# A change to a kernel

A Trainium2 kernel in raw Bass. Each change is traced through the code before it is run; then its result is given, and at the end why.

## The inputs

From the reference program:

~~~python
D_MODEL = 2048
BATCH = 1
SEQ = 512
DEPTH = 1
HEAD_DIM = 128
ATTN_HEADS = 8
ATTN_KV_HEADS = 2
ATTN_WIDTH = ATTN_HEADS * HEAD_DIM
KV_WIDTH = ATTN_KV_HEADS * HEAD_DIM
DN_HEADS = 8
DN_KEY_DIM = 128
DN_VAL_DIM = 128
DN_KEY_WIDTH = DN_HEADS * DN_KEY_DIM
DN_VAL_WIDTH = DN_HEADS * DN_VAL_DIM
MIX_WIDTH = ATTN_WIDTH + DN_VAL_WIDTH
N_DIR = 2
DN_QKV_WIDTH = 2 * DN_KEY_WIDTH + DN_VAL_WIDTH
IN_WIDTH = ATTN_WIDTH + 2 * KV_WIDTH + DN_QKV_WIDTH + DN_VAL_WIDTH + 2 * N_DIR * DN_HEADS
SHORT_CONV = 3
FFN_CONV = 3
D_FF = 5632
GRID_W = 64
ROPE_THETA = 10000.0
Q_BLOCK = 128
DN_CHUNK = 64
NORM_EPS = 1e-6
N_MOD = 6
kernel_name = "hymba_axial_gqa_gated_deltanet_convffn_adaln"
_drawn_inputs = setup_inputs
def setup_inputs(seed: int = 0) -> dict:
    key = jax.random.key(seed)
    ks = jax.random.split(key, 17)
    f32 = jnp.float32
    nrm = lambda k_, shape, s: jax.random.normal(k_, shape, f32) * s
    x = jax.random.normal(ks[0], (BATCH, SEQ, D_MODEL), f32)
    c = jax.random.normal(ks[1], (BATCH, D_MODEL), f32)
    w_ada = nrm(ks[2], (DEPTH, D_MODEL, N_MOD * D_MODEL), D_MODEL ** -0.5)
    b_ada = nrm(ks[3], (DEPTH, N_MOD * D_MODEL), 0.02)
    w_in = nrm(ks[4], (DEPTH, D_MODEL, IN_WIDTH), D_MODEL ** -0.5)
    attn_q_norm = 1.0 + nrm(ks[5], (DEPTH, HEAD_DIM), 0.02)
    attn_k_norm = 1.0 + nrm(ks[6], (DEPTH, HEAD_DIM), 0.02)
    dn_conv_w = nrm(ks[7], (DEPTH, SHORT_CONV, DN_QKV_WIDTH), SHORT_CONV ** -0.5)
    dn_A_log = jnp.log(jax.random.uniform(ks[8], (DEPTH, N_DIR, DN_HEADS), f32, 1.0, 16.0))
    dt = jnp.exp(jax.random.uniform(ks[9], (DEPTH, N_DIR, DN_HEADS), f32,
                                    float(np.log(1e-3)), float(np.log(1e-1))))
    dn_dt_bias = dt + jnp.log(-jnp.expm1(-dt))
    dn_norm_w = 1.0 + nrm(ks[10], (DEPTH, DN_VAL_DIM), 0.02)
    w_out = nrm(ks[11], (DEPTH, MIX_WIDTH, D_MODEL), MIX_WIDTH ** -0.5)
    w_up = nrm(ks[12], (DEPTH, D_MODEL, 2 * D_FF), D_MODEL ** -0.5)
    w_ffn_conv = nrm(ks[13], (DEPTH, FFN_CONV, 2 * D_FF), FFN_CONV ** -0.5)
    b_ffn_conv = nrm(ks[14], (DEPTH, 2 * D_FF), 0.02)
    w_down = nrm(ks[15], (DEPTH, D_FF, D_MODEL), D_FF ** -0.5)
    final_norm = 1.0 + nrm(ks[16], (D_MODEL,), 0.02)
    return {"x": x, "c": c, "w_ada": w_ada, "b_ada": b_ada, "w_in": w_in,
            "attn_q_norm": attn_q_norm, "attn_k_norm": attn_k_norm, "dn_conv_w": dn_conv_w,
            "dn_A_log": dn_A_log, "dn_dt_bias": dn_dt_bias, "dn_norm_w": dn_norm_w,
            "w_out": w_out, "w_up": w_up, "w_ffn_conv": w_ffn_conv, "b_ffn_conv": b_ffn_conv,
            "w_down": w_down, "final_norm": final_norm}
def setup_inputs(seed=0):
    import zlib
    import numpy as np
    out = dict(_drawn_inputs(seed))
    spreads = {}
    factors = {'attn_q_norm': 8.0,
     'attn_k_norm': 8.0,
     'dn_norm_w': 7.012,
     'b_ffn_conv': 4.912,
     'final_norm': 2.906}
    for name, (base, spread) in spreads.items():
        noise = np.random.default_rng([zlib.crc32(name.encode()), seed]).standard_normal(out[name].shape)
        drawn = base * np.exp(spread * noise) if base else spread * noise
        out[name] = __import__('jax').numpy.asarray(drawn.astype(out[name].dtype))
    for name, factor in factors.items():
        out[name] = (out[name] * factor).astype(out[name].dtype)
    return out
~~~

## The kernel

This version passes the check below. Parts that the changes do not touch are left out, as marked.

~~~python
from contextlib import ExitStack
import concourse.bass as bass
from concourse import mybir
ALU = mybir.AluOpType
ACT = mybir.ActivationFunctionType
AX = mybir.AxisListType
F32 = mybir.dt.float32
F32R = mybir.dt.float32r
BF16 = mybir.dt.bfloat16
P = 128
S = 512
DM = 2048
KT = DM // P
NB = S // P
HEADS = 8
KV_HEADS = 2
DFF = 5632
FT = DFF // P
CHUNKS = 4
FC = FT // CHUNKS
EPS = 1e-6
LOG_EXP = "natural_log_exp_and_others"
BIG = 1e30
UK = 8
# ... lines 25 to 29 left out
C_ID, C_ONE, C_EPS, C_ROT = 0, 128, 256, 258
# ... lines 31 to 41 left out
V_CONV = 115
V_FCONV = V_CONV + 72
V_FB = V_FCONV + 264
V_N = V_FB + 88
# ... lines 46 to 55 left out
    for d, (upto, after) in enumerate(((p <= f, p > f), (p >= f, p < f))):
# ... lines 57 to 78 left out
        self.sem, self.per = sem, per
    def after(self, i, k=None):
        return self.sem, i * self.per + (self.per if k is None else k)
def build(nc, A, out):
    ctx = ExitStack()
    with ctx:
        def sb(name, shape, dt=F32, where=ctx):
            return where.enter_context(nc.sbuf_tensor(name, shape, dt))
        def sem(name):
            return ctx.enter_context(nc.semaphore(name))
        def signal(name, per=1):
            return Signal(sem(name), per)
        act_hi = sb("act_hi", [P, KT, S], F32R)
# ... lines 92 to 96 left out
        act_lo = sb("act_lo", [P, KT, S], F32R)
        raw = [sb(f"raw{i}", [P, UK, P]) for i in range(2)]
        w_hi = [sb(f"w_hi{i}", [P, UK, P], F32R) for i in range(2)]
        w_lo = [sb(f"w_lo{i}", [P, UK, P], F32R) for i in range(2)]
        cst = sb("cst_sb", [P, C_N])
        col = sb("col", [P, V_N])
# ... lines 103 to 165 left out
        mh_hi = sb("mh_hi", [P, FC, S], F32R, mlp)
        mh_lo = sb("mh_lo", [P, FC, S], F32R, mlp)
        rstd = sb("rstd", [P, S], F32, mlp)
        gp = sb("gp", [P, 2, S + 2], F32, mlp)
        sb("after_gp", [P, 120], F32, mlp)
        cv = sb("cv", [P, 2, S], F32, mlp)
        prod = sb("prod", [P, S], F32, mlp)
        hn2 = sb("hn2", [P, 2, S], F32, mlp)
        hT = sb("hT", [P, KT, S], F32, mlp)
        sqacc = sb("sqacc", [P, S], F32, mlp)
        sq = sb("sq", [P, S], F32, mlp)
# ... lines 177 to 183 left out
        mhf_hi = mh_hi[:].rearrange("p t n -> p (t n)")
        mhf_lo = mh_lo[:].rearrange("p t n -> p (t n)")
        pw = [ctx.enter_context(nc.psum_tensor(f"pw{i}", [P, S], F32)) for i in range(2)]
        pdt = ctx.enter_context(nc.psum_tensor("pd", [P, 6, S], F32))
        pd = [pdt[:, i, :] for i in range(6)]
# ... lines 189 to 194 left out
        first_bank = [pw[0][:], pw[1][:], pd[0], pd[1], pd[2], pd[3]]
        summed_rows = [k for k in range(KT) if k not in TURNED_ROWS]
        def first_steps(j, k):
            return len(summed_rows) * j + summed_rows.index(k) + 1
        def first_turns(j, k):
            return len(TURNED_ROWS) * j + TURNED_ROWS.index(k) + 1
# ... lines 201 to 211 left out
        ones = cst[:, C_ONE:C_ONE + P]
# ... lines 213 to 215 left out
        w_in, w_out, w_up, w_down = A["w_in"][0], A["w_out"][0], A["w_up"][0], A["w_down"][0]
        HEAD0 = 8
        OUT0 = HEAD0 + 10 * HEADS
        MLP0 = OUT0 + 2 * KT
        MLP_PER = 4 * FC + 2 * KT
        raw_in = [sem(f"raw_in{i}") for i in range(2)]
        hi_made = signal("hi_made")
        lo_made = signal("lo_made")
        unit_used = signal("unit_used")
        tile_taken = signal("tile_taken")
        out_taken = signal("out_taken")
        up_taken = signal("up_taken")
        consts_in, x_loaded, rows_in, c_in = sem("consts_in"), sem("x_loaded"), sem("rows_in"), sem("c_in")
# ... lines 229 to 235 stand in the diff
        first_sum, first_out = signal("first_sum"), signal("first_out")
        ada_step = signal("ada_step", KT)
        ada_sum = signal("ada_sum")
        ada_out = signal("ada_out")
        block = ctx.enter_context(nc.Block())
        conv_step = signal("conv_step", 9)
        gcur_made = signal("gcur_made")
        gu_made = signal("gu_made", 2)
# ... lines 244 to 313 left out
        sq_made, sq_added = signal("sq_made", KT), signal("sq_added", KT)
        ssum, rstd_step, scale2_made = signal("ssum"), signal("rstd_step", 2), signal("scale2_made")
        sqacc_step = signal("sqacc_step")
        h2_step, h2_hi, h2_lo = signal("h2_step", KT), signal("h2_hi", KT), signal("h2_lo", KT)
        sqacc_again = signal("sqacc_again")
        fconv_step = signal("fconv_step", 6)
        fsilu, fprod = signal("fsilu"), signal("fprod")
        mh_hi_made, mh_lo_made = signal("mh_hi_made"), signal("mh_lo_made")
# ... lines 322 to 324 left out
        TAPS = 3
        @block.sync
        def _(sp):
            sp.dma_start(cst[:, 0:C_FIRST], A["shape_constants"][:, 0:C_FIRST]).then_inc(consts_in, 16)
            sp.dma_start(rows[0:16, 5, :], A["c"].rearrange("o (n p) -> (o n) p", p=P)).then_inc(c_in, 16)
            for b in range(NB):
                sp.dma_start(x_in[:, b, :], A["x"][0, b * P:(b + 1) * P, :]).then_inc(x_loaded, 16)
            sp.dma_start(cst[:, C_FIRST:C_N], A["shape_constants"][:, C_FIRST:C_N]).then_inc(more_in, 16)
            sp.dma_start(wba, w_in[:, COL_BA:COL_BA + 32].rearrange("(k p) n -> p k n", p=P)).then_inc(ba_in, 16)
            def load(slot, u, src, n_k, first=False):
                if not first:
                    sp.wait_ge(lo_made.sem, u - 1)
                sp.dma_start(raw[slot][:, 0:n_k, :], src.rearrange("(k p) n -> p k n", p=P)).then_inc(raw_in[slot], 16)
            def tile(u, w, column, first=False):
                for j in range(2):
                    load(j, u + j, w[j * UK * P:(j + 1) * UK * P, bass.ds(column, P)], UK, first)
            def first_unit(u):
                rows_of = lambda k0, k1: w_in[k0 * P:k1 * P, :]
                if u >= 9 and u % 3 != 1:
                    k0 = 12 if u == 9 else 14
                    src, dst = rows_of(k0, k0 + 2)[:, COL_KA:COL_KA + 4 * P], raw[u % 2][:].rearrange("p (k t) n -> p k (t n)", t=4)
                elif u < 9 and u % 3 < 2:
                    c0 = (COL_KA, COL_VA)[u % 3]
                    src, dst = rows_of(4 * (u // 3), 4 * (u // 3) + 4)[:, c0:c0 + 2 * P], \
                        raw[u % 2][:].rearrange("p (k t) n -> p k (t n)", t=2)
                else:
                    src, dst = rows_of(4 * (u // 3), 4 * (u // 3) + 4), None
                if u >= 2:
                    sp.wait_ge(lo_made.sem, u - 1)
                if dst is not None:
                    sp.dma_start(dst, src.rearrange("(k p) n -> p k n", p=P)).then_inc(raw_in[u % 2], 16)
                    return
                by_tile = raw[u % 2][:].rearrange("p (k t) n -> p k t n", t=2)
                for t, (c0, landed) in enumerate(((COL_K, raw_in[u % 2]), (COL_Q, q_in))):
                    sp.dma_start(by_tile[:, :, t, :], src[:, c0:c0 + P].rearrange("(k p) n -> p k n", p=P)).then_inc(landed, 16)
            for u in range(12):
                first_unit(u)
            for t, c0 in ((2, COL_V), (3, COL_QA), (4, COL_Z)):
                tile(HEAD0 + 2 * t, w_in, c0)
            with sp.Fori(2, HEADS + 1) as after:
                for t, c0 in enumerate((COL_K, COL_Q, COL_V, COL_QA, COL_Z)):
                    tile(HEAD0 - 10 + 10 * after + 2 * t, w_in, after * P + (c0 - P))
            out_rows = w_out.rearrange("(k g p) n -> g p k n", g=2, p=P)
            for g in range(2):
                with sp.Fori(0, KT // 2) as i:
# ... lines 370 to 383 stand in the diff
            for b in range(NB):
                for i, scaled in enumerate((scaled_v, scaled_a)):
                    sp.wait_ge(scaled.sem, b + 1)
                    sp.dma_start(out[0, b * P:(b + 1) * P, i * half:(i + 1) * half], otok[:, b, i * half:(i + 1) * half]) \
                        .then_inc(stored, 16)
            sp.wait_ge(stored, 2 * 16 * NB)
        def at(t, i, width=S):
            return t[:, bass.ds(i * width, width)]
        @block.gpsimd
        def _(pool):
            for j, (k0, k1) in enumerate(PIECES):
                for k in range(KT):
                    slot, landed, _ = first_slot(j, k)
# ... lines 397 to 402 left out
                    pool.dma_start(slot.rearrange("p (s n) -> p s n", s=2), rows_k[:, :, k0 * P:k1 * P]).then_inc(landed, 16)
# ... lines 404 to 406 left out
            def ada_load(h, k, first=False):
                if not (first and k < 2):
                    pool.wait_ge(ada_step.sem, h * KT + k - 1)
                pool.dma_start(ada_w[k % 2][:], A["w_ada"][0, k * P:(k + 1) * P, bass.ds((4 + h) * ADA_W, ADA_W)]) \
                    .then_inc(ada_in[k % 2], 16)
            def head(h, first=False):
                loads = {0: (2,), 1: (3,), 2: (4,), 3: (5, 6), 4: (7, 8), 5: (9, 10), 6: (11, 12, 13, 14, 15)}
                ada_load(h, 0, first)
                ada_load(h, 1, first)
                for n in range(LEVELS):
# ... lines 417 to 423 left out
                    nc.gpsimd.tensor_tensor(LTm, CT, mask, ALU.mult).then_inc(lm_made.sem, 1)
# ... lines 425 to 436 left out
        def _(act):
# ... lines 438 to 450 left out
            def split(q, slot, ahead=True):
                act.wait_ge(raw_in[slot], 16 * (q + 1))
                if ahead:
                    act.wait_ge(unit_used.sem, 2 * q + slot - 1)
                nc.scalar.activation(w_hi[slot][:], raw[slot][:], ACT.Copy).then_inc(hi_made.sem, 1)
            def evacuate(h, t, first=False):
                act.wait_ge(unit_used.sem, HEAD0 + 10 * h + 2 * t + 2)
# ... lines 458 to 463 left out
                nc.scalar.activation(dst, pw[t % 2][:], ACT.Copy).then_inc(tile_taken.sem, 1)
            act.wait_ge(*c_sum.after(0))
            nc.scalar.activation(cond[:], pd[3][:, 0:KT], ACT.Silu).then_inc(cond_made.sem, 1)
            nc.scalar.preload_act_table_set(LOG_EXP)
            act.wait_ge(*gate_row_sum.after(0))
            nc.scalar.activation(gates[:, 0, :], pd[2][:, 0:16], ACT.Copy).then_inc(gates_made.sem, 1)
# ... lines 470 to 477 left out
            nc.scalar.activation(nrm[:, 1, :], nrm[:, 0, :], ACT.Ln, scale=1.0 / DM, bias=eps1).then_inc(x_rstd.sem, 1)
# ... lines 479 to 486 left out
            for m in range(KT):
                act.wait_ge(*xt_sum.after(0, m + 1))
                nc.scalar.activation(x_feat[:, m, :], pd[m % 4], ACT.Copy).then_inc(x_turned.sem, 1)
# ... lines 490 to 492 left out
            for j, (k0, k1) in enumerate(PIECES):
                act.wait_ge(*first_out.after(j))
                for m in range(k0, k1):
                    nc.scalar.activation(act_hi[:, m, :], x_feat[:, m, :], ACT.Identity, scale=mod[:, 16 + m:17 + m],
                                         bias=mod[:, m:m + 1]).then_inc(hn_hi.sem, 1)
                    if m >= 2:
                        act.wait_ge(*hn_lo.after(0, m - 1))
                    nc.scalar.activation(hn_tmp[m % 2], x_feat[:, m, :], ACT.Identity, scale=mod[:, 16 + m:17 + m],
                                         bias=mod[:, m:m + 1]).then_inc(hn_full.sem, 1)
# ... lines 502 to 556 left out
            def head(h, first=False, out=False):
# ... lines 558 to 573 left out
                nc.scalar.activation(sqa, at(mixedf, h), ACT.Square).then_inc(sq_done.sem, 1)
                nc.scalar.activation(at(mixedf, HEADS + h), at(mixedf, HEADS + h), ACT.Silu).then_inc(silu_done.sem, 1)
                for part in (0, 1, 2):
                    act.wait_ge(*conv_step.after(h, 3 * (part + 1)))
                    nc.scalar.activation(act3[:, part, :], act3[:, part, :], ACT.Silu).then_inc(silu_done.sem, 1)
                    if part < 2:
                        act.wait_ge(*silu_done.after(h, part + 2))
                        nc.scalar.activation(tmp[:, part, :], act3[:, part, :], ACT.Square).then_inc(sq_done.sem, 1)
# ... lines 582 to 587 left out
                for i, (bank, scale, eps) in enumerate(((3, 1.0, eps1), (5, float(P), eps128), (2, 1.0 / P, eps1))):
                    act.wait_ge(*ss_sum.after(h, i + 1))
                    nc.scalar.activation(rstds[i], pd[bank], ACT.Ln, scale=scale, bias=eps).then_inc(ln_done.sem, 1)
# ... lines 591 to 600 left out
                for i, (to, bank) in enumerate(((ktf, pd[2]), (vtf, pd[0]))):
                    act.wait_ge(*tr_sum.after(h, i + 1))
                    nc.scalar.activation(to, bank, ACT.Copy).then_inc(tok_done.sem, 1)
# ... lines 604 to 607 left out
                def turned(b):
                    act.wait_ge(*pt_sum.after(h, b + 1))
                    nc.scalar.activation(PT[:, :, b * P:(b + 1) * P], blocks(pd[0]), ACT.Copy).then_inc(pt_taken.sem, 1)
                def level(n):
# ... lines 612 to 617 left out
                    nc.scalar.activation(Zf, zb, ACT.Copy).then_inc(z_taken.sem, 1)
# ... lines 619 to 642 left out
                nc.scalar.activation(two(TT), pd23, ACT.Copy).then_inc(tt_taken.sem, 1)
                def new_value(c):
                    nc.scalar.activation(vh[:, 0, :], pd[0][:, c * P:(c + 1) * P], ACT.Copy).then_inc(vf_made.sem, 1)
# ... lines 646 to 648 left out
                nc.scalar.activation(two(WT[:]), pd23, ACT.Copy).then_inc(wt_taken.sem, 1)
# ... lines 650 to 660 left out
                nc.scalar.activation(tmp[:, 1, :], pd[2], ACT.Ln, scale=1.0 / P, bias=eps1).then_inc(onorm.sem, 1)
                act.wait_ge(*onorm.after(h, 2))
                nc.scalar.activation(tmp[:, 1, :], tmp[:, 1, :], ACT.Exp, scale=-0.5).then_inc(onorm.sem, 1)
            head(0, first=True)
            with act.Fori(1, HEADS - 1) as h:
# ... lines 666 to 671 left out
            for m in range(10, KT):
                split((OUT0 + m + 1) // 2, (m + 1) % 2)
                for t in range(3 * (m - 10), min(3 * (m - 9), KT)):
                    act.wait_ge(*x2_sum.after(0, t + 1))
                    nc.scalar.activation(hT[:, t, :], pd[t % 6], ACT.Copy).then_inc(x2_taken.sem, 1)
                take_sum(m)
            def square(m):
                act.wait_ge(out_taken.sem, m + 1)
# ... lines 680 to 689 stand in the diff
                act.wait_ge(*rstd_step.after(i, 1))
                nc.scalar.activation(rstd[:], rstd[:], ACT.Exp, scale=-0.5).then_inc(rstd_step.sem, 1)
            inverse_rms(0)
            act.wait_ge(out_taken.sem, KT)
            nc.scalar.activation(gp[:, :, 0:1], cst[:, C_ZERO:C_ZERO + 2].unsqueeze(2), ACT.Copy).then_inc(up_taken.sem, 1)
            nc.scalar.activation(gp[:, :, S + 1:S + 2], cst[:, C_ZERO:C_ZERO + 2].unsqueeze(2), ACT.Copy).then_inc(up_taken.sem, 1)
            for m in range(KT):
# ... lines 697 to 705 stand in the diff
                        act.wait_ge(unit_used.sem, 2 * pair + 2 * part + 2)
                        act.wait_ge(fconv_step.sem, 6 * n + 3 * part + 3)
                        nc.scalar.activation(gp[:, part, 1:S + 1], pw[part][:], ACT.Copy).then_inc(up_taken.sem, 1)
                    split(pair + 1, 0)
                    up(0)
                    split(pair + 1, 1)
                    act.wait_ge(fconv_step.sem, 6 * n + 9)
                    nc.scalar.activation(cv[:, 0, :], cv[:, 0, :], ACT.Silu).then_inc(fsilu.sem, 1)
                    split(pair + 2, 0)
                    up(1)
                    split(pair + 2, 1)
                    act.wait_ge(*fprod.after(n))
                    act.wait_ge(unit_used.sem, 2 * base)
                    nc.scalar.activation(at(mhf_hi, f), prod[:], ACT.Copy).then_inc(mh_hi_made.sem, 1)
                def down(m, j=None):
                    split(base + 2 * FC + m + 1, 0)
# ... lines 722 to 732 stand in the diff
                        for j in range(2):
                            down(2 * i + j, j)
                else:
                    with act.Fori(0, KT) as m:
                        down(m)
            def turned(m, j):
# ... lines 739 to 745 stand in the diff
                turned(KT - 2 + j, j)
            act.wait_ge(*ssum.after(1))
            nc.scalar.activation(nrm[:, 1, :], pd[0][:, 0:NB], ACT.Ln, scale=1.0 / DM, bias=eps1).then_inc(rstd_step.sem, 1)
            act.wait_ge(*rstd_step.after(1, 1))
            nc.scalar.activation(nrm[:, 2, :], nrm[:, 1, :], ACT.Exp, scale=-0.5).then_inc(rstd_step.sem, 1)
            act.wait_ge(*rstd_step.after(1))
            act.wait_ge(fin_taken.sem, KT)
            for b in range(NB):
# ... lines 754 to 756 left out
        def _(dve):
            V = nc.vector
            def low(q, slot):
                dve.wait_ge(hi_made.sem, 2 * q + slot + 1)
                V.tensor_tensor(w_lo[slot][:], raw[slot][:], w_hi[slot][:].bitcast(F32), ALU.subtract).then_inc(lo_made.sem, 1)
            def first_add(j, k):
                acc = first_accumulator(j)
                n = first_steps(j, k)
                w, landed, value = first_slot(j, k)
                dve.wait_ge(landed, value)
                if k == 0:
# ... lines 768 to 771 left out
                    V.tensor_scalar(acc, w, cond[:, k:k + 1], None, ALU.mult).then_inc(first_step.sem, 1)
                else:
                    dve.wait_ge(first_step.sem, n - 1)
                    V.scalar_tensor_tensor(acc, w, cond[:, k:k + 1], acc, ALU.mult, ALU.add).then_inc(first_step.sem, 1)
            def first_columns(j):
# ... lines 777 to 779 left out
                V.tensor_tensor(mod[:, k0:k1], pd[5][:, 0:n], col[:, V_BADA + k0:V_BADA + k1], ALU.add)
                V.scalar_tensor_tensor(mod[:, 16 + k0:16 + k1], pd[5][:, n:2 * n], 1.0, col[:, V_BADA + 16 + k0:V_BADA + 16 + k1],
                                       ALU.add, ALU.add).then_inc(first_out.sem, 1)
            def ada_one(h, k):
                w = ada_w[k % 2][:]
                dve.wait_ge(ada_in[k % 2], 16 * (8 * h + k // 2 + 1))
                if k == 0:
                    V.tensor_scalar(ada_acc[:], w, cond[:, k:k + 1], None, ALU.mult).then_inc(ada_step.sem, 1)
                else:
                    dve.wait_ge(ada_step.sem, KT * h + k)
                    V.scalar_tensor_tensor(ada_acc[:], w, cond[:, k:k + 1], ada_acc[:], ALU.mult, ALU.add).then_inc(ada_step.sem, 1)
            def ada_columns(h):
                dve.wait_ge(*ada_sum.after(h))
                V.tensor_tensor(at(mod, h + 4, 8), pd[5][:, 0:8], at(col, h + 4, 8), ALU.add).then_inc(ada_out.sem, 1)
            def normed(m):
                dve.wait_ge(*hn_hi.after(0, m + 1))
                dve.wait_ge(*hn_full.after(0, m + 1))
                V.tensor_tensor(act_lo[:, m, :], hn_tmp[m % 2], act_hi[:, m, :].bitcast(F32), ALU.subtract).then_inc(hn_lo.sem, 1)
            dve.wait_ge(*cond_made.after(0))
            lows = ({12: 0, 14: 1}, {6: 2, 10: 3, 14: 4}, {6: 5, 10: 6, 14: 7}, {8: 8, 12: 9, 14: 10}, {12: 11})
            for j, (k0, k1) in enumerate(PIECES):
                for k in summed_rows:
                    first_add(j, k)
                    if j == 0 and k == 6:
                        dve.wait_ge(*cols_sum.after(0))
                        V.tensor_copy(col[:, 0:443], pd[0][:, 0:443]).then_inc(cols_made.sem, 1)
                        V.tensor_copy(col[:, 443:V_N], pd[1][:, 0:V_N - 443]).then_inc(cols_made.sem, 1)
                    if k in lows[j]:
                        low(lows[j][k] // 2, lows[j][k] % 2)
                    if j == 1 and k == 13:
                        dve.wait_ge(*ba_split.after(0, 1))
                        V.tensor_tensor(wba_lo[:], wba, wba_hi[:].bitcast(F32), ALU.subtract).then_inc(ba_split.sem, 1)
# ... lines 812 to 830 left out
            V.scalar_tensor_tensor(flat(1), t_x, 0.0, log_x, ALU.max, ALU.add).then_inc(gate_v.sem, 1)
            dve.wait_ge(*gate_v.after(0, 3))
            V.scalar_tensor_tensor(four(flat(1)), four(flat(1)), -1.0, gates[:, 1, :].unsqueeze(1).broadcast_to([P, NB, 16]),
                                   ALU.mult, ALU.mult).then_inc(gate_v.sem, 1)
            V.scalar_tensor_tensor(t_b, t_b, 0.0, log_b, ALU.min, ALU.subtract).then_inc(gate_v.sem, 1)
# ... lines 836 to 839 left out
            def kv_rotated(g):
                dve.wait_ge(*kv_rot.after(g))
                V.tensor_tensor(rotsin, pd[1], sinT, ALU.mult).then_inc(kv_step.sem, 1)
                V.tensor_tensor(ka[:, g, :], ka[:, g, :], cosT, ALU.mult).then_inc(kv_step.sem, 1)
                dve.wait_ge(*kv_step.after(g, 3))
                V.tensor_tensor(ka[:, g, :], ka[:, g, :], rotsin, ALU.add).then_inc(kv_step.sem, 1)
# ... lines 846 to 869 left out
            def head(h, first=False, out=False):
# ... lines 871 to 941 left out
                def level(n):
                    dve.wait_ge(*a_sum.after(h, n))
                    for d in range(2):
                        part = alternate(Tf[d], 1 << n)[:, :, d]
# ... lines 946 to 983 left out
                V.tensor_tensor(EG[:], EG[:], both(act3[:, 1, :]), ALU.mult).then_inc(qd_made.sem, 1)
# ... lines 985 to 987 left out
                V.tensor_scalar(at(mixedf, h), pd[1], 1.0, None, ALU.mult).then_inc(av_taken.sem, 1)
                spread = ktok[:].unsqueeze(1).broadcast_to([P, 2, NB, P])
                dve.wait_ge(*tok_done.after(h, 1))
                V.tensor_tensor(kg, spread, factor(3), ALU.mult).then_inc(kg_made.sem, 1)
                V.tensor_tensor(kd, spread, factor(2), ALU.mult).then_inc(kd_made.sem, 1)
                s(7)
                ada_next(11)
                for c in range(NB):
# ... lines 996 to 1002 left out
                    for d in range(2):
                        if c < NB - 1:
# ... lines 1005 to 1008 left out
                            else:
                                dve.wait_ge(*state_made.after(h, 2 * (c - 1) + d + 1))
                                V.scalar_tensor_tensor(st[:, d, :], st[:, d, :], glast[:, d, cc:cc + 1], pd[2 + d][:, 0:P],
                                                       ALU.mult, ALU.add).then_inc(state_made.sem, 1)
# ... lines 1013 to 1016 left out
                V.scalar_tensor_tensor(act3[:, 1, :], pd[4], col[:, V_DNW:V_DNW + 1], tmp[:, 1, :],
                                       ALU.mult, ALU.mult).then_inc(mix_step.sem, 1)
                dve.wait_ge(*mix_step.after(h, 1))
                V.tensor_tensor(at(mixedf, HEADS + h), act3[:, 1, :], at(mixedf, HEADS + h), ALU.mult).then_inc(mix_step.sem, 1)
            head(0, first=True)
            with dve.Fori(1, HEADS - 1) as h:
# ... lines 1023 to 1027 left out
            V.tensor_scalar(mod[:, 64:80], mod[:, 64:80], 1.0, None, ALU.add).then_inc(scale2_made.sem, 1)
            dve.wait_ge(*mx_lo.after(0))
            V.memset(sqacc[:], 0.0).then_inc(sqacc_step.sem, 1)
            def residual(unit_end, m, bank, gate):
                dve.wait_ge(unit_used.sem, unit_end)
                V.scalar_tensor_tensor(at(hTf, m), bank, mod[:, bass.ds(gate + m, 1)], at(hTf, m), ALU.mult, ALU.add) \
                    .then_inc(out_taken.sem, 1)
            def add_square(m):
                dve.wait_ge(sq_made.sem, m + 1)
                dve.wait_ge(sqacc_step.sem, 1 + m)
                V.tensor_tensor(sqacc[:], sqacc[:], sq[:], ALU.add).then_inc(sqacc_step.sem, 1)
            def add_sum(t):
                dve.wait_ge(*x2_taken.after(0, t + 1))
                dve.wait_ge(sums_taken.sem, t + 1)
                V.scalar_tensor_tensor(hT[:, t, :], sums[t], mod[:, 32 + t:33 + t], hT[:, t, :], ALU.mult, ALU.add) \
                    .then_inc(sums_added.sem, 1)
            for m in range(10, KT):
                low((OUT0 + m + 1) // 2, (m + 1) % 2)
                for t in range(max(0, 3 * (m - 11)), 3 * (m - 10)):
                    if t < 12:
                        add_sum(t)
            low((OUT0 + KT) // 2, 1)
# ... lines 1050 to 1061 stand in the diff
                dve.wait_ge(*h2_hi.after(0, m + 1))
                V.scalar_tensor_tensor(act_lo[:, m, :], hn2[:, m % 2, :], mod[:, 48 + m:49 + m], act_hi[:, m, :].bitcast(F32),
                                       ALU.add, ALU.subtract).then_inc(h2_lo.sem, 1)
            for m in range(KT):
                if m >= 2:
                    dve.wait_ge(*h2_lo.after(0, m - 1))
                V.scalar_tensor_tensor(hn2[:, m % 2, :], hT[:, m, :], mod[:, 64 + m:65 + m], rstd[:], ALU.mult, ALU.mult) \
# ... lines 1069 to 1124 stand in the diff
            chunk(CHUNKS - 1, last=True)
            dve.wait_ge(*rstd_step.after(1))
            dve.wait_ge(fin_taken.sem, KT)
            for b in range(NB):
                left = otok[:, b, 0:DM // 2]
                V.tensor_scalar(left, left, nrm[:, 2, b:b + 1], None, ALU.mult).then_inc(scaled_v.sem, 1)
        @block.tensor
        def _(pe):
            M, TR = pe.matmul, pe.transpose
            def out_part(g, q, slot, ks):
                if ks[0] == 0:
                    pe.wait_ge(lo_made.sem, 2 * q + slot + 1)
                for k in ks:
                    t = OUT_TILES[g][k]
                    M(pw[slot][:], w_hi[slot][:, k, :], act_hi[:, t, :], start=k == 0, stop=False)
                    M(pw[slot][:], w_hi[slot][:, k, :], act_lo[:, t, :], start=False, stop=False)
                    ins = M(pw[slot][:], w_lo[slot][:, k, :], act_hi[:, t, :], start=False, stop=k == UK - 1)
                if ks[-1] == UK - 1:
                    ins.then_inc(unit_used.sem, 1)
            def part(q, slot, ks, bank, n_k=UK, k0=None, hi=act_hi, lo=act_lo, ready=None):
                k0 = slot * UK if k0 is None else k0
                ks = range(n_k) if ks is None else ks
                if ks[0] == 0:
                    pe.wait_ge(lo_made.sem, 2 * q + slot + 1)
                for k in ks:
                    if ready:
                        pe.wait_ge(*ready(k0 + k))
                    first, last = slot == 0 and k == 0, slot == 1 and k == n_k - 1
                    M(bank, w_hi[slot][:, k, :], hi[:, k0 + k, :], start=first, stop=False)
                    M(bank, w_hi[slot][:, k, :], lo[:, k0 + k, :], start=False, stop=False)
                    ins = M(bank, w_lo[slot][:, k, :], hi[:, k0 + k, :], start=False, stop=last)
                if ks[-1] == n_k - 1:
                    ins.then_inc(unit_used.sem, 1)
# ... lines 1158 to 1170 left out
            def whole(q, bank, n_k=(UK, UK), hi=act_hi, lo=act_lo, ready=None):
                part(q, 0, None, bank, n_k=n_k[0], k0=0, hi=hi, lo=lo, ready=ready)
                part(q, 1, None, bank, n_k=n_k[1], k0=n_k[0], hi=hi, lo=lo, ready=ready)
# ... lines 1174 to 1184 left out
            M(pd[2][:, 0:32], ones[0:1, :], arow, start=True, stop=True).then_inc(gate_row_sum.sem, 1)
# ... lines 1186 to 1196 left out
            def first_turned(j, k):
                w, landed, value = first_slot(j, k)
                pe.wait_ge(landed, value)
# ... lines 1200 to 1219 left out
            def first_unit(u, k0, k1, end=True):
                if k0 % 4 == 0 or u % 3 != 1:
                    pe.wait_ge(lo_made.sem, u + 1)
                s = u % 2
                tiles = (0, 1, 2, 3) if u in (9, 11) else ((0, 1), (2, 3), (4, 5))[u % 3 if u < 9 else 2]
                base = 4 * (u // 3) if u not in (9, 11) else k0
# ... lines 1226 to 1305 left out
            def head(h, g, first=False, out=False):
# ... lines 1307 to 1445 left out
                for c in range(NB):
                    at_block = (c, NB - 1 - c)
                    if c:
# ... lines 1449 to 1452 left out
                        for d, cc in enumerate(at_block):
                            M(blk(pd[4], cc), st[:, d, :], blk(EG[:, d, :], cc), start=False, stop=True, skip_group_check=True)
                    for d, cc in enumerate(at_block):
                        pe.wait_ge(*new_made[d].after(h, c + 1))
                        if c < NB - 1:
                            M(pd[2 + d][:, 0:P], kd[:, d, cc, :], vh[:, d, :], start=True, stop=True).then_inc(s_sum.sem, 1)
                    for d, cc in enumerate(at_block):
                        ins = M(blk(pd[4], cc), vh[:, d, :], DD[:, d, cc, :], start=c == 0 and d == 0, stop=True,
# ... lines 1461 to 1465 left out
                M(pd[2], ones, tmp[:, 0, :], start=True, stop=True).then_inc(sso_sum.sem, 1)
            head(0, 0, first=True)
            with pe.Fori(1, HEADS // 2) as h:
                head(h, 0)
            with pe.Fori(HEADS // 2, HEADS - 1) as h:
# ... lines 1471 to 1473 left out
            for m in range(10, KT):
                pe.wait_ge(sums_taken.sem, m - 1)
                out_part(0, (OUT0 + m) // 2, m % 2, range(UK))
# ... lines 1477 to 1482 left out
                    for b in range(NB):
                        ins = TR(pd[t % 6][:, b * P:(b + 1) * P], xs[:, t % X_SLOTS, b, :], ident)
                    ins.then_inc(x2_sum.sem, 1)
            pe.wait_ge(*mx_lo.after(0))
            for m in range(2):
                pe.wait_ge(sums_taken.sem, KT - 1 + m)
                out_part(1, (OUT0 + KT) // 2, m, range(UK))
            with pe.Fori(1, KT // 2) as i:
# ... lines 1491 to 1506 stand in the diff
                    pe.wait_ge(out_taken.sem, KT * (c + 1) + m - 1)
                    pe.wait_ge(mh_lo_made.sem, FC * c + 6)
# ... lines 1509 to 1515 stand in the diff
                    down(0, 0)
                    down(1, 1)
                with pe.Fori(1 if last else 0, KT // 2) as i:
                    for j in range(2):
                        down(2 * i + j, j)
                        if last:
                            turn_back(2 * i + j - 2, j)
            chunk(0, first=True)
            with pe.Fori(1, CHUNKS - 1) as c:
                chunk(c)
            chunk(CHUNKS - 1, last=True)
# ... lines 1527 to 1533 stand in the diff
_INS = ["x", "c", "w_ada", "b_ada", "w_in", "attn_q_norm", "attn_k_norm", "dn_conv_w", "dn_A_log", "dn_dt_bias",
        "dn_norm_w", "w_out", "w_up", "w_ffn_conv", "b_ffn_conv", "w_down", "final_norm"]
def kernel(**inputs):
    import numpy as np
    import concourse.bacc as bacc
    from concourse.bass_utils import run_bass_kernel_spmd
    nc = bacc.Bacc("TRN2", target_bir_lowering=False, num_devices=1)
# ... lines 1541 to 1551 left out
~~~

## The check

Each version is built for the chip and then run in the instruction-level simulator with its race detector on. The run must end, and the outputs must be finite and agree with the reference within bounds. A version can fail by a data race, a semaphore race, a deadlock, NaN or inf, wrong values, a read of memory that it has not written, or a refusal by the build. The simulator fills memory that was never written with NaN and refuses most reads of bytes that still belong to an earlier tile.

## Change 1, to the kernel above

~~~diff
--- before.py
+++ after.py
@@ -229,7 +229,7 @@
         x2_in, stored, ba_in, small_in = [sem(f"x2_in{i}") for i in range(X_SLOTS)], sem("stored"), sem("ba_in"), sem("small_in")
         lvl_in = [sem(f"lvl_in{i}") for i in range(2)]
         ada_in = [sem(f"ada_in{i}") for i in range(2)]
-        q_in = sem("q_in")
+        q_in, up_in = sem("q_in"), sem("up_in")
         summed_in = [sem(f"summed_in{i}") for i in range(len(summed_slots))]
         turned_in = [sem(f"turned_in{i}") for i in range(2)]
         first_step, first_gemv = signal("first_step"), signal("first_gemv")
@@ -370,14 +370,23 @@
                     for j in range(2):
                         sp.wait_ge(lo_made.sem, OUT0 + KT * g - 1 + 2 * i + j)
                         sp.dma_start(raw[j][:], out_rows[g][:, :, bass.ds((2 * i + j) * P, P)]).then_inc(raw_in[j], 16)
-            with sp.Fori(0, CHUNKS) as c:
-                with sp.Fori(0, FC) as f:
+            def chunk(c, first=0):
+                with sp.Fori(first, FC) as f:
                     for part in range(2):
                         tile(MLP0 + MLP_PER * c + 4 * f + 2 * part, w_up, part * DFF + (c * FC + f) * P)
                 with sp.Fori(0, KT) as m:
                     u = MLP0 + MLP_PER * c + 4 * FC + 2 * m
                     for j, (k0, n_k) in enumerate(((0, 6), (6, FC - 6))):
                         load(j, u + j, w_down[bass.ds((c * FC + k0) * P, n_k * P), bass.ds(m * P, P)], n_k)
+            for i in range(4):
+                sp.wait_ge(lo_made.sem, MLP0 + i - 1)
+                by_tile = raw[i % 2][:].rearrange("p (k t) n -> p k t n", t=2)
+                for t, landed in enumerate((raw_in[i % 2], up_in)):
+                    rows_i = w_up[4 * i * P:4 * (i + 1) * P, t * DFF:t * DFF + P]
+                    sp.dma_start(by_tile[:, :, t, :], rows_i.rearrange("(k p) n -> p k n", p=P)).then_inc(landed, 16)
+            chunk(0, first=1)
+            with sp.Fori(1, CHUNKS) as c:
+                chunk(c)
             for j in range(2):
                 load(j, MLP0 + CHUNKS * MLP_PER + j, w_down[0:UK * P, 0:P], UK)
             half = DM // 2
@@ -680,10 +689,14 @@
                 act.wait_ge(sqacc_step.sem, 1 + m)
                 nc.scalar.activation(sq[:], at(hTf, m), ACT.Square).then_inc(sq_made.sem, 1)
             split((OUT0 + KT) // 2, 1)
-            with act.Fori(0, KT // 2) as i:
+            with act.Fori(0, KT // 2 - 1) as i:
                 for j in range(2):
                     split((OUT0 + KT) // 2 + i + 1, j)
                     square(2 * i + j)
+            for j in range(2):
+                act.wait_ge(up_in, 16 * (j + 1))
+                split(MLP0 // 2, j)
+                square(KT - 2 + j)
             def inverse_rms(i):
                 act.wait_ge(*ssum.after(i))
                 nc.scalar.activation(rstd[:], pd[0], ACT.Ln, scale=1.0 / DM, bias=eps1).then_inc(rstd_step.sem, 1)
@@ -697,9 +710,23 @@
                 act.wait_ge(*h2_step.after(0, m + 1))
                 nc.scalar.activation(act_hi[:, m, :], hn2[:, m % 2, :], ACT.Identity, bias=mod[:, 48 + m:49 + m]) \
                     .then_inc(h2_hi.sem, 1)
-            def chunk(c, last=False):
+                if m in (6, 10):
+                    act.wait_ge(up_in, 16 * (3 + (6, 10).index(m)))
+                    split(MLP0 // 2 + 1, (6, 10).index(m))
+            def first_up(part):
+                act.wait_ge(unit_used.sem, MLP0 + 4)
+                nc.scalar.activation(gp[:, part, 1:S + 1], pw[part][:], ACT.Copy).then_inc(up_taken.sem, 1)
+            split(MLP0 // 2 + 2, 0)
+            first_up(0)
+            first_up(1)
+            split(MLP0 // 2 + 2, 1)
+            act.wait_ge(fconv_step.sem, 9)
+            nc.scalar.activation(cv[:, 0, :], cv[:, 0, :], ACT.Silu).then_inc(fsilu.sem, 1)
+            act.wait_ge(*fprod.after(0))
+            nc.scalar.activation(mh_hi[:, 0, :], prod[:], ACT.Copy).then_inc(mh_hi_made.sem, 1)
+            def chunk(c, first=0, last=False):
                 base = MLP0 // 2 + MLP_PER // 2 * c
-                with act.Fori(0, FC) as f:
+                with act.Fori(first, FC) as f:
                     n = FC * c + f
                     pair = base + 2 * f
                     def up(part):
@@ -722,11 +749,12 @@
                     split(base + 2 * FC + m + 1, 1)
                     if last:
                         act.wait_ge(out_taken.sem, KT * CHUNKS + m + 1)
-                        act.wait_ge(sqacc_step.sem, KT + 1 + m)
+                        act.wait_ge(sqacc_step.sem, KT + m)
                         nc.scalar.activation(sq[:], at(hTf, m), ACT.Square).then_inc(sq_made.sem, 1)
                         if j is not None:
                             turned(m - 2, j)
                 if last:
+                    nc.scalar.preload_act_table_set(LOG_EXP)
                     down(0)
                     down(1)
                     with act.Fori(1, KT // 2) as i:
@@ -739,7 +767,8 @@
                 act.wait_ge(fin_sum.sem, m + 1)
                 nc.scalar.activation(otok[:, :, bass.ds(m * P, P)], pd[1 + j].rearrange("p (b n) -> p b n", n=P), ACT.Copy) \
                     .then_inc(fin_taken.sem, 1)
-            with act.Fori(0, CHUNKS - 1) as c:
+            chunk(0, first=1)
+            with act.Fori(1, CHUNKS - 1) as c:
                 chunk(c)
             chunk(CHUNKS - 1, last=True)
             for j in range(2):
@@ -1050,12 +1079,17 @@
             for t in range(12, KT):
                 add_sum(t)
             dve.wait_ge(*sums_added.after(0))
-            with dve.Fori(0, KT // 2) as i:
+            def out_tile(i, j, last=False):
+                m = 2 * i + j
+                low((OUT0 + KT) // 2 + i + 1, j)
+                residual(OUT0 + KT + m + 1, m, pw[j][:], 32)
+                if not last:
+                    add_square(m)
+            with dve.Fori(0, KT // 2 - 1) as i:
                 for j in range(2):
-                    m = 2 * i + j
-                    low((OUT0 + KT) // 2 + i + 1, j)
-                    residual(OUT0 + KT + m + 1, m, pw[j][:], 32)
-                    add_square(m)
+                    out_tile(i, j)
+            out_tile(KT // 2 - 1, 0)
+            out_tile(KT // 2 - 1, 1, last=True)
             dve.wait_ge(*rstd_step.after(0))
             dve.wait_ge(*scale2_made.after(0))
             def h2_low(m):
@@ -1069,56 +1103,66 @@
                     .then_inc(h2_step.sem, 1)
                 if m:
                     h2_low(m - 1)
+                if m in (8, 12):
+                    low(MLP0 // 2 + 1, (8, 12).index(m))
             h2_low(KT - 1)
             V.memset(cv[:, 0, 0:1], 0.0).then_inc(fconv_step.sem, 3)
             V.memset(cv[:, 1, 0:1], 0.0).then_inc(fconv_step.sem, 3)
-            def chunk(c, last=False):
+            def convolve(n, part):
+                w = [col[:, bass.ds(V_FCONV + 2 * FT * j + part * FT + n, 1)] for j in range(TAPS)]
+                bias = col[:, bass.ds(V_FB + part * FT + n, 1)]
+                dve.wait_ge(up_taken.sem, 2 * n + part + 3)
+                V.tensor_scalar(cv[:, part, :], gp[:, part, 0:S], w[0], bias, ALU.mult, ALU.add) \
+                    .then_inc(fconv_step.sem, 1)
+                for j in (1, 2):
+                    dve.wait_ge(fconv_step.sem, 6 * n + 6 + 3 * part + j)
+                    V.scalar_tensor_tensor(cv[:, part, :], gp[:, part, j:j + S], w[j], cv[:, part, :], ALU.mult, ALU.add) \
+                        .then_inc(fconv_step.sem, 1)
+            def gated(n, f):
+                dve.wait_ge(*fsilu.after(n))
+                dve.wait_ge(*fconv_step.after(n + 1))
+                V.tensor_tensor(prod[:], cv[:, 0, :], cv[:, 1, :], ALU.mult).then_inc(fprod.sem, 1)
+                dve.wait_ge(*mh_hi_made.after(n))
+                V.tensor_tensor(at(mhf_lo, f), prod[:], at(mhf_hi, f).bitcast(F32), ALU.subtract) \
+                    .then_inc(mh_lo_made.sem, 1)
+            low(MLP0 // 2 + 2, 0)
+            convolve(0, 0)
+            low(MLP0 // 2 + 2, 1)
+            convolve(0, 1)
+            gated(0, 0)
+            def chunk(c, first=0, last=False):
                 base = MLP0 // 2 + MLP_PER // 2 * c
-                with dve.Fori(0, FC) as f:
+                with dve.Fori(first, FC) as f:
                     n = FC * c + f
                     pair = base + 2 * f
-                    def convolve(part):
-                        w = [col[:, bass.ds(V_FCONV + 2 * FT * j + part * FT + n, 1)] for j in range(TAPS)]
-                        bias = col[:, bass.ds(V_FB + part * FT + n, 1)]
-                        dve.wait_ge(up_taken.sem, 2 * n + part + 3)
-                        V.tensor_scalar(cv[:, part, :], gp[:, part, 0:S], w[0], bias, ALU.mult, ALU.add) \
-                            .then_inc(fconv_step.sem, 1)
-                        for j in (1, 2):
-                            dve.wait_ge(fconv_step.sem, 6 * n + 6 + 3 * part + j)
-                            V.scalar_tensor_tensor(cv[:, part, :], gp[:, part, j:j + S], w[j], cv[:, part, :], ALU.mult, ALU.add) \
-                                .then_inc(fconv_step.sem, 1)
                     low(pair + 1, 0)
-                    convolve(0)
+                    convolve(n, 0)
                     low(pair + 1, 1)
                     low(pair + 2, 0)
-                    convolve(1)
+                    convolve(n, 1)
                     low(pair + 2, 1)
-                    dve.wait_ge(*fsilu.after(n))
-                    dve.wait_ge(*fconv_step.after(n + 1))
-                    V.tensor_tensor(prod[:], cv[:, 0, :], cv[:, 1, :], ALU.mult).then_inc(fprod.sem, 1)
-                    dve.wait_ge(*mh_hi_made.after(n))
-                    V.tensor_tensor(at(mhf_lo, f), prod[:], at(mhf_hi, f).bitcast(F32), ALU.subtract) \
-                        .then_inc(mh_lo_made.sem, 1)
+                    gated(n, f)
                 def down(m, j, reused=True):
                     low(base + 2 * FC + m + 1, 0)
                     low(base + 2 * FC + m + 1, 1)
                     residual(2 * base + 4 * FC + 2 * m + 2, m, pw[j][:], 80)
                     if last:
-                        dve.wait_ge(sq_made.sem, KT + m + 1)
-                        dve.wait_ge(sqacc_step.sem, KT + 1 + m)
-                        V.tensor_tensor(sqacc[:], sqacc[:], sq[:], ALU.add).then_inc(sqacc_step.sem, 1)
                         if reused:
                             dve.wait_ge(fin_sum.sem, m - 1)
                         dve.wait_ge(out_taken.sem, KT * CHUNKS + m + 1)
                         V.tensor_scalar(hn2[:, j, :], at(hTf, m), col[:, bass.ds(V_FN + m, 1)], None, ALU.mult) \
                             .then_inc(fin_made.sem, 1)
+                        dve.wait_ge(sq_made.sem, KT + m + 1)
+                        dve.wait_ge(sqacc_step.sem, KT + m)
+                        V.tensor_tensor(sqacc[:], sqacc[:], sq[:], ALU.add).then_inc(sqacc_step.sem, 1)
                 if last:
                     down(0, 0, reused=False)
                     down(1, 1, reused=False)
                 with dve.Fori(1 if last else 0, KT // 2) as i:
                     for j in range(2):
                         down(2 * i + j, j)
-            with dve.Fori(0, CHUNKS - 1) as c:
+            chunk(0, first=1)
+            with dve.Fori(1, CHUNKS - 1) as c:
                 chunk(c)
             V.memset(sqacc[:], 0.0).then_inc(sqacc_again.sem, 1)
             dve.wait_ge(*sqacc_again.after(0))
@@ -1491,16 +1535,32 @@
                 for j in range(2):
                     pe.wait_ge(out_taken.sem, 2 * i + j - 1)
                     out_part(1, (OUT0 + KT) // 2 + i, j, range(UK))
-            pe.wait_ge(sqacc_step.sem, KT + 1)
+            pe.wait_ge(sqacc_step.sem, KT)
             pe.wait_ge(*x2_taken.after(0))
-            M(pd[0], ones, sqacc[:], start=True, stop=True).then_inc(ssum.sem, 1)
+            M(pd[0], ones, sqacc[:], start=True, stop=False)
+            pe.wait_ge(sq_made.sem, KT)
+            M(pd[0], ones, sq[:], start=False, stop=True).then_inc(ssum.sem, 1)
+            def first_up():
+                pe.wait_ge(out_taken.sem, KT)
+                pe.wait_ge(up_taken.sem, 2)
+                for i in range(4):
+                    pe.wait_ge(lo_made.sem, MLP0 + i + 1)
+                    for k in range(4):
+                        m = 4 * i + k
+                        pe.wait_ge(*h2_lo.after(0, m + 1))
+                        for t in range(2):
+                            w = 2 * k + t
+                            M(pw[t][:], w_hi[i % 2][:, w, :], act_hi[:, m, :], start=m == 0, stop=False)
+                            M(pw[t][:], w_hi[i % 2][:, w, :], act_lo[:, m, :], start=False, stop=False)
+                            ins = M(pw[t][:], w_lo[i % 2][:, w, :], act_hi[:, m, :], start=False, stop=m == KT - 1)
+                    ins.then_inc(unit_used.sem, 1)
             def chunk(c, first=False, last=False):
                 base = MLP0 // 2 + MLP_PER // 2 * c
-                def up(f, ready=None):
+                def up(f):
                     for j in range(2):
                         pe.wait_ge(out_taken.sem, KT * (c + 1) - 1 + j)
                         pe.wait_ge(up_taken.sem, 2 * (FC * c + f) + j + 1)
-                        whole(base + 2 * f + j, pw[j][:], ready=ready if j == 0 else None)
+                        whole(base + 2 * f + j, pw[j][:])
                 def down(m, j):
                     q, bank = base + 2 * FC + m, pw[j][:]
                     pe.wait_ge(up_taken.sem, 2 * FC * (c + 1) + 1 + j)
@@ -1509,7 +1569,7 @@
                     part(q, 0, None, bank, n_k=6, k0=0, hi=mh_hi, lo=mh_lo)
                     part(q, 1, None, bank, n_k=FC - 6, k0=6, hi=mh_hi, lo=mh_lo, ready=lambda k: (mh_lo_made.sem, FC * c + k + 1))
                 if first:
-                    up(0, ready=lambda k: h2_lo.after(0, k + 1))
+                    first_up()
                 with pe.Fori(1 if first else 0, FC) as f:
                     up(f)
                 if last:
@@ -1527,7 +1587,7 @@
             for j in range(2):
                 pe.wait_ge(fin_taken.sem, KT - 3 + j)
                 turn_back(KT - 2 + j, j)
-            pe.wait_ge(sqacc_step.sem, 2 * KT + 1)
+            pe.wait_ge(sqacc_step.sem, 2 * KT)
             for b in range(NB):
                 ins = M(pd[0][:, b:b + 1], sqacc[:, b * P:(b + 1) * P], ones[:, 0:1], start=True, stop=True)
             ins.then_inc(ssum.sem, 1)
~~~

### Trace

**Step 1. Hunks in order.**
- `up_in`: one new semaphore.
- sync: units 120 to 123 of `raw` are filled by four pairs of DMAs. Half of each goes to `raw_in[i % 2]`, half to `up_in`. The chunk 0 loop then starts at f=1.
- act: the last out tile is peeled with waits on `up_in`. Splits of pair 61 sit inside the h2 loop. `first_up`, the Silu and the `mh_hi` copy for f=0 are peeled. `sqacc_step` waits drop by one, and a table preload is added.
- vector: the last `add_square` is dropped, lows of pair 61 move into the h2 loop, `convolve` and `gated` are hoisted, and the order inside `down` changes.
- tensor: `ssum` becomes two matmuls on `pd[0]`. `first_up` interleaves both `pw` banks. The final `sqacc_step` wait becomes 2*KT.

**Step 2. Unit numbers.** OUT0 = 8+80 = 88, MLP0 = 120, MLP_PER = 76. The old f=0 used units 120 to 123, two tiles of two loads. The new code uses the same four units, with `wait_ge(lo_made.sem, MLP0 + i - 1)`: 119, 120, 121, 122. Each adds 16 to `raw_in[i % 2]`, so later waits `16 * (q + 1)` keep their counts. `chunk(0, first=1)` starts with unit 124, and its wait is 123. The numbering agrees.

**Step 3. Layout.** The destination is `p (k t) n -> p k t n` at `t`, so block 2k+t holds row tile 4i+k of half t. The PE reads `w = 2 * k + t` into `pw[t]` against `act_hi[:, 4i+k]`. Half 0 is columns 0..127, half 1 starts at DFF. This is consistent with f=0 gate and value. Each bank starts at m=0 and stops at m=15; the two groups are in different banks.

**Step 4. Who orders the second half of each unit?** The only landing signal of half t=1 is `up_in`. ACT does `act.wait_ge(up_in, 16 * (j + 1))` and then `split(MLP0 // 2, j)`, which reads all of `raw[j]`. Is `up_in >= 16` proof that unit 120's half has landed? Unit 120's DMA is issued after lo_made >= 119, unit 121's after lo_made >= 120. The latter comes from `low(59, 1)`, unit 119, whose split is the j=1 of ACT's trip i=6 in the shortened loop. That trip is before the `up_in` wait and does not need unit 120. So SP may issue unit 121's `up_in` DMA while unit 120's is still in flight.

The Trainium skill's DMA page (why a DMA increments by 16) says a DMA's engines post their increments independently, and that two DMAs in flight on one semaphore let the wait pass before the first has fully landed. Here 16 can be made up of, for instance, 10 increments of unit 120 and 6 of unit 121. The same queue gives no completion order across the DMA engines.

**Step 5. Does the second wait have the same trouble?** For unit 121 the wait is 32. Unit 122 is issued once lo_made >= 121, which is `low(60, 0)`, following `split(60, 0)`. Nothing there needs unit 121's half to have landed. So the increments of unit 122 can also fill up the 32. For 48 at m=6, unit 123 is issued after lo_made >= 122, `low(60, 1)`, again without unit 122 landed. Only the last wait, 64, needs every increment.

**Step 6. Could `raw_in` cover it?** `split` also waits `raw_in[slot] >= 16 * (q + 1)`, but that is the t=0 half, a separate DMA issued earlier. Completion of it says nothing about the t=1 half. The old `q_in` has the same look, so it needs comparing: it is used by u = 2, 5, 8 and 10. Unit 5 waits lo_made >= 4, so unit 3 has been lowered, and unit 2 before it in units' order; unit 10 waits 9, past unit 8. Its increments never overlap. `up_in` is raised by adjacent units, which do overlap. The printed code otherwise keeps a semaphore per slot (`raw_in`, `ada_in`, `lvl_in`).

**Step 7. Deadlock in the h2 loop?** ACT m=6: `split(61, 0)` needs unit_used >= 121. PE unit 120 needs h2_lo 4, which DVE gives in its m=4 trip. ACT m=10: `split(61, 1)` needs 122, hence h2_lo 8, given in DVE's m=8 trip before its `low(61, 0)`. That low needs hi_made 123, from ACT m=6. DVE m=12 needs hi_made 124, from ACT m=10. `split(62, 0)` needs 123, that is h2_lo 12, and unit 122 lowered at m=8. `split(62, 1)` needs 124, all h2_lo. The chain is acyclic.

**Step 8. Peeled f=0.** `first_up` waits unit_used 124 and raises up_taken to 3 and 4; DVE `convolve(0, part)` waits 3 and 4. fconv_step is 6 after the memsets, 9 after part 0, 12 after part 1. Silu waits 9, `gated` waits `fconv_step.after(1)` = 12. PE `up(1)` waits up_taken 3 and 4, so `pw` is drained first. `gp` has no earlier convolve reader, so for `gp` the missing fconv wait costs nothing.

**Step 9. Sum of squares.** sqacc_step is 1 + 15 = 16 after the adds. `square(15)` waits 16, met. PE waits 16, multiplies sqacc with stop=False, waits sq_made 16 and adds `sq` of m=15. The next `sq` write comes in the last chunk, long after `ssum`. There ACT waits KT + m: m=0 at 16, m=1 at 17 after DVE's add. The final PE wait is 32 = 16 + 16. PE's `wait_ge(out_taken.sem, KT)` covers the last `residual` read of `pw[1]`.

**Step 10. Reordered `down`.** `hn2[:, j]` is written after fin_sum m-1 and out_taken 64+m+1. The add then waits sq_made and its own previous step. ACT's square does not wait on the add of the same m, so no cycle appears. The preload of LOG_EXP changes only table loads.

**Step 11. Weighing.** Counts, layout, progress and accumulation hold together. What stays open is `up_in`, raised by DMAs of neighbouring units that can be in flight together and waited on at 16, 32 and 48. That is a wait which different increments can meet; the possible stale read of `raw` by `split` follows from it. The semaphore race is therefore expected to be reported first, at the wait of 16 or at an overlapping increment. The remaining doubt is whether the detector takes DMAs of one queue as ordered.

Verdict before the run: it fails with a semaphore race (chance of passing: 17 in 100).

### Result

The version failed with a semaphore race.

~~~text
SemaphoreRace: Activation (I-1880) waits for semaphore $124 up_in >= 16, which can be met by SP (I-247) (incremented it to 16) and also by SP (I-250) (incremented it to 32): on hardware the wait may pass after either.
~~~

## Trying a fix

Steps 4 and 5 found it: the message's `up_in >= 16` is ACT's wait before `split(MLP0 // 2, 0)`, met by unit 120's DMA (I-247) or unit 121's (I-250). One semaphore per slot is needed. Separately, `first_up` lost the `fconv_step` wait that also ordered the memset of `cv[:, 0, 0:1]` before `convolve(0, 0)`.

~~~diff
--- before.py
+++ after.py
@@ -230,5 +230,5 @@
         lvl_in = [sem(f"lvl_in{i}") for i in range(2)]
         ada_in = [sem(f"ada_in{i}") for i in range(2)]
-        q_in, up_in = sem("q_in"), sem("up_in")
+        q_in, up_in = sem("q_in"), [sem(f"up_in{i}") for i in range(2)]
         summed_in = [sem(f"summed_in{i}") for i in range(len(summed_slots))]
         turned_in = [sem(f"turned_in{i}") for i in range(2)]
@@ -382,5 +382,5 @@
                 sp.wait_ge(lo_made.sem, MLP0 + i - 1)
                 by_tile = raw[i % 2][:].rearrange("p (k t) n -> p k t n", t=2)
-                for t, landed in enumerate((raw_in[i % 2], up_in)):
+                for t, landed in enumerate((raw_in[i % 2], up_in[i % 2])):
                     rows_i = w_up[4 * i * P:4 * (i + 1) * P, t * DFF:t * DFF + P]
                     sp.dma_start(by_tile[:, :, t, :], rows_i.rearrange("(k p) n -> p k n", p=P)).then_inc(landed, 16)
@@ -695,5 +695,5 @@
                     square(2 * i + j)
             for j in range(2):
-                act.wait_ge(up_in, 16 * (j + 1))
+                act.wait_ge(up_in[j], 16)
                 split(MLP0 // 2, j)
                 square(KT - 2 + j)
@@ -712,8 +712,9 @@
                     .then_inc(h2_hi.sem, 1)
                 if m in (6, 10):
-                    act.wait_ge(up_in, 16 * (3 + (6, 10).index(m)))
+                    act.wait_ge(up_in[(6, 10).index(m)], 32)
                     split(MLP0 // 2 + 1, (6, 10).index(m))
             def first_up(part):
                 act.wait_ge(unit_used.sem, MLP0 + 4)
+                act.wait_ge(fconv_step.sem, 3 * part + 3)
                 nc.scalar.activation(gp[:, part, 1:S + 1], pw[part][:], ACT.Copy).then_inc(up_taken.sem, 1)
             split(MLP0 // 2 + 2, 0)
~~~

Slot 0 counts units 120 and 122. Unit 122 is issued after `lo_made` 121, so after ACT's wait for 16 and the split. Slot 1 is alike with units 121 and 123, and each wait for 32 needs both DMAs. One more semaphore is used. The waits for 3 and 6 are met by the memsets, which follow `h2_low(KT - 1)` and need nothing from `first_up`, so no cycle arises. A fault hidden in the reordered last chunk remains the main risk. Chance of passing: 84 in 100.

The patched version passed the check.

The pass confirms the pair `up_in` and its waits of 16 and 32; the patched version was not run on a chip. The pair cures the fault and gives up no part of the change: units 120 and 121 may still be in flight together. The added `fconv_step` wait is more order than the message asks for. It holds ACT's copies into `gp` until the memsets are done, and no run tested it alone, so its need is not proven.

## Why change 1 failed

The deciding rule is in the Trainium skill's page on DMA bandwidth and descriptors: a DMA's engines post their increments independently, so two DMAs in flight on one semaphore can fill a count between them.

Before the change each of these units came in by one DMA on `raw_in` of its slot, and `load` waits `lo_made` >= u - 1, so the previous unit of that slot had been lowered first. `up_in` lost the separation by slot.

On a chip `split` could read part of `raw` before it lands, so harm is possible there (not run).

The trace in hindsight. Step 4 decided it, and step 5 extends it correctly to 32 and 48. A detail of step 1 is off: ACT peels the last trip, which is the two out tiles 14 and 15, not one tile. Step 6 on `q_in` rests partly on left-out lines: the ACT waits on `q_in` are not printed. The result settles the doubt of step 11: the checker does not take the increments of these two DMAs of one queue as ordered. The pass of the patched version supports steps 7, 9 and 10. Step 8's claim that the missing `fconv_step` wait "costs nothing" overlooks the memset of `cv[:, 0, 0:1]`, which that wait also ordered before `convolve(0, 0)`; no run tested this, since the patched version adds the wait.

To carry over. When a change makes several DMAs raise one new semaphore, work out for each wait whether the next DMA can be issued before the earlier one has been waited for. If it can, an intermediate multiple of 16 proves nothing about the earlier transfer.
